# A change to a kernel

A Trainium2 kernel in raw Bass. Each change is traced through the code before it is run; then its result is given, and at the end why.

## The inputs

From the reference program:

~~~python
D_MODEL = 1024
BATCH = 1
SEQ = 256
DEPTH = 1
CHUNK = 64
EPS = 1e-6
GLA_HEADS = 4
GLA_DK = 128
GLA_DV = 128
GLA_LOWRANK = 16
GLA_TAU = 16.0
GLA_QK = GLA_HEADS * GLA_DK
GLA_V = GLA_HEADS * GLA_DV
SGU_GROUPS = 4
SGU_GROUP_DIM = 128
SGU_BLOCK = 128
SGU_W = SGU_GROUPS * SGU_GROUP_DIM
PEER_HEADS = 8
PEER_DKEY = 256
PEER_NKEYS = 128
PEER_TOPK = 16
PEER_EXPERTS = PEER_NKEYS * PEER_NKEYS
PEER_TOKEN_BLOCK = 128
IN_COLS = (GLA_QK, GLA_QK, GLA_V, GLA_V, GLA_LOWRANK, SGU_W, SGU_W, D_MODEL, D_MODEL)
IN_WIDTH = sum(IN_COLS)
GRID_W = 64
CTX_LEN = 256
RET_HEADS = 4
RET_DK = 256
RET_DV = 512
RET_CHUNK = 128
FOURIER_GROUPS = 4
FOURIER_DG = 256
D_FF = 2816
ROPE_BASE = 10000.0
N_MOD = 9
RET_QK = RET_HEADS * RET_DK
RET_V = RET_HEADS * RET_DV
FOURIER_W = FOURIER_GROUPS * FOURIER_DG
IN_COLS_2 = 2 * RET_QK + 2 * RET_V + FOURIER_W + 2 * D_MODEL
_drawn_inputs = setup_inputs
def setup_inputs(seed=0):
    out = dict(first_inputs(seed))
    for name, value in second_inputs(seed + 1).items():
        if name != "x":
            out[name + "_2"] = value
    return out
def setup_inputs(seed=0):
    import zlib
    import numpy as np
    out = dict(_drawn_inputs(seed))
    spreads = {}
    factors = {'gla_norm_g': 3.865,
     'sgu_ln_g': 6.014,
     'sgu_ln_b': 6.093,
     'sgu_b': 3.85,
     'final_g': 2.771,
     'c_ctx_2': 3.789,
     'b_ada_2': 3.154,
     'norm_ffn1_2': 8.0,
     'norm_mix_2': 8.0,
     'ret_gn_w_2': 25.823,
     'norm_ffn2_2': 31.095,
     'norm_final_2': 8.103}
    for name, (base, spread) in spreads.items():
        noise = np.random.default_rng([zlib.crc32(name.encode()), seed]).standard_normal(out[name].shape)
        drawn = base * np.exp(spread * noise) if base else spread * noise
        out[name] = __import__('jax').numpy.asarray(drawn.astype(out[name].dtype))
    for name, factor in factors.items():
        out[name] = (out[name] * factor).astype(out[name].dtype)
    return out
~~~

## The kernel

This version passes the check below. Parts that the changes do not touch are left out, as marked.

~~~python
import concourse.bass as bass
from concourse import mybir
from contextlib import ExitStack
F32 = mybir.dt.float32
F32R = mybir.dt.float32r
U32 = mybir.dt.uint32
ACT = mybir.ActivationFunctionType
ALU = mybir.AluOpType
AXX = mybir.AxisListType.X
P = 128
D = 1024
KB = D // P
T = 256
TT = T // P
EPS = 1e-6
HEADS = 4
CHUNK = 64
NCK = T // CHUNK
TAU = 16.0
PEER_HEADS, TOPK, NKEYS = 8, 16, 128
SLOTS = PEER_HEADS * TOPK
NEG = -3.0e38
FF = 2816 // P
# ... lines 24 to 33 stand in the diff
    ("feat", 28),
# ... lines 35 to 42 stand in the diff
    ("four", 8),
# ... lines 44 to 47 left out
C0, _n = {}, 0
for _name, _count in ORDER:
    C0[_name] = _n
    _n += _count
NCH = _n
# ... lines 53 to 58 left out
NCOLS = _n
# ... lines 60 to 66 stand in the diff
    def __init__(self, eng, sem, spacer=None):
        self.eng, self.sem, self.spacer, self.n, self.it, self.per = eng, sem, spacer, 0, None, 0
    def link(self, ins):
        self.n += 1
        ins.then_inc(self.sem, 1)
        self.eng.wait_ge(self.sem, at(self.n, self.per, self.it))
    def apart(self):
        self.eng.sem_inc(self.spacer, 1)
    def begin(self, it, per):
        self.it, self.per, self.start = it, per, self.n
# ... lines 77 to 79 left out
        self.it, self.per = None, 0
# ... lines 81 to 86 left out
def build(nc, a, out):
    ctx = ExitStack()
    with ctx:
        s = Sems(nc, ctx)
        base = 16512
        place = [0]
        def sb(name, shape, offset=None, dt=F32):
            size = 4
            for d in shape[1:]:
                size *= d
            if offset is None:
                offset = place[0]
            place[0] = offset + (size + 31) // 32 * 32
            return nc.alloc_sbuf_tensor_at(name, shape, dt, offset=base + offset)
        RAW = sb("RAW", [P, 4, 1024], 0)
        WH = sb("WH", [P, 4, 1024], dt=F32R)
        WL = sb("WL", [P, 4, 1024], dt=F32R)
        H = sb("H", [P, KB, T])
        XH = sb("XH", [P, KB, T], dt=F32R)
        XL = sb("XL", [P, KB, T], dt=F32R)
        AHP = place[0]
        AH = sb("AH", [P, 2, T], dt=F32R)
        AL = sb("AL", [P, 2, T], dt=F32R)
        REG = place[0]
        G = sb("G", [P, NKEYS, T])
        CL = sb("CL", [P, NCOLS])
        MOD = sb("MOD", [P, MODB, 2])
# ... lines 114 to 120 stand in the diff
        CS = sb("CS", [P, KB, 32])
        SELM = sb("SELM", [P, 2])
# ... lines 123 to 127 left out
        ALR = sb("ALR", [32, T])
# ... lines 129 to 143 left out
        LNG = sb("LNG", [P, 512])
        LNB = sb("LNB", [P, 512])
        ST6 = sb("ST6", [P, TT, 6])
        MV = sb("MV", [P, TT, 2])
        TMPM = sb("TMPM", [P, 2, T])
# ... lines 149 to 156 stand in the diff
        ML = sb("ML", [P, KB, T], dt=F32R)
        SC = sb("SC", [P, 16, TT, NKEYS], REG)
# ... lines 159 to 167 left out
        VAL = sb("VAL", [P, TT, PEER_HEADS, TOPK])
# ... lines 169 to 172 left out
        EQ = sb("EQ", [P, PEER_HEADS, TOPK, TOPK])
# ... lines 174 to 186 stand in the diff
        HX = sb("HX", [P, KB, 2 * T], 57344)
        XH2 = sb("XH2", [P, KB * 2 * T], REG, dt=F32R)
# ... lines 189 to 193 left out
        HT = sb("HT", [P, 2, 2 * T])
# ... lines 195 to 201 stand in the diff
        R3 = place[0]
# ... lines 203 to 229 left out
        ps = ctx.enter_context(nc.psum_tensor("ps", [P, 8, 512], F32))
# ... lines 231 to 237 left out
        landed = [s[f"raw_landed{j}"] for j in range(4)]
        hi_ready = s["hi_ready"]
        lo_ready = s["lo_ready"]
        chunk_done = s["chunk_done"]
        ring_evac = s["ring_evac"]
        ADA, ADA_END = C0["ada"], C0["ada"] + MODB
        def split_index(c):
            return c if c < ADA else c - MODB
        U_ALR, U_FEAT = 3, 4
# ... lines 247 to 253 stand in the diff
        block = ctx.enter_context(nc.Block())
        @block.sync
        def _(sp):
            def load(slot, c, count=0):
                sp.dma_start(RAW[:, slot, :], a["wstream"][c]).then_inc(landed[slot], 16)
            sp.dma_start(H[:, :, :], a["xT"]).then_inc(s["x_landed"], 16)
            sp.dma_start(CL[:, :], a["cols"]).then_inc(s["cols_landed"], 16)
            for c in range(4):
# ... lines 262 to 285 stand in the diff
                sp.dma_start(out[:, k, :], HX[:, k, 0:T]).then_inc(s["out_written"], 16)
# ... lines 287 to 306 stand in the diff
            pool.dma_start(IDENT2[:, :], a["ident"]).then_inc(s["tables_landed"], 16)
            pool.wait_ge(s["norm_out"], (N_FINAL + 1) * KB)
            pool.dma_start(DIST[:, :, :, :], a["dist"]).then_inc(s["tables_landed"], 16)
            pool.wait_ge(chunk_done, C0["heads"])
# ... lines 311 to 316 left out
        def _(act):
            step = Tally(act, s["act_step"])
            def split_hi(c, it=None, n=0):
                slot = c % 4
                act.wait_ge(landed[slot], at(16 * (c // 4 + 1), 4 * n, it))
                if c >= 4:
                    act.wait_ge(chunk_done, at(c - 3, n, it))
                act.activation(WH[:, slot, :], RAW[:, slot, :], ACT.Copy).then_inc(hi_ready, 1)
# ... lines 325 to 337 left out
            def norm(n, src, tmp, rms, xh, ready, shift=None):
# ... lines 339 to 342 left out
                if xh is not None:
# ... lines 344 to 350 stand in the diff
            split_hi(1)
# ... lines 352 to 354 left out
            for c in range(0, 13):
                split_hi(c + 2)
                if c in (4, 8, 12):
                    n = c // 4 - 1
                    act.wait_ge(chunk_done, c + 1)
                    act.activation((KT, VT, SV)[n][:, :, :], ps[:, 4 + 2 * (n % 2):6 + 2 * (n % 2), :],
                                   (ACT.Copy, ACT.Copy, ACT.Gelu_apprx_tanh)[n]).then_inc(s["tok_ready"], 1)
# ... lines 362 to 413 left out
            def scores(i, j, it):
                act.wait_ge(s["scores_ready"], at(j + 5, 4, it) if it is not None else i + 5)
                dst = SC[:, bass.ds(it * 4 + j, 1), :, :] if it is not None else SC[:, i:i + 1, :, :]
                act.activation(dst, ps[:, 4 + j, 0:2 * P].rearrange("p (o a k) -> p o a k", o=1, a=TT),
                               ACT.Copy).then_inc(s["sc_ready"], 1)
            act.sem_inc(s["sc_ready"], 4)
            with act.Fori(0, 3) as it:
# ... lines 421 to 424 left out
                        scores(None, j - 1, it)
# ... lines 426 to 438 stand in the diff
            act.activation(CS[:, :, 0:2], CS2[:, :, :], ACT.Silu).then_inc(s["cs_ready"], 1)
# ... lines 440 to 489 stand in the diff
            with act.Fori(0, (CTX_E - 2) // 4) as it:
# ... lines 491 to 497 stand in the diff
                    act.wait_ge(s["ctx_early"], 16)
# ... lines 499 to 501 left out
                    norm_root(N_CTX1, RMS5[:, C_])
# ... lines 503 to 517 stand in the diff
                    if ahead:
                        split_hi(c + 2, it, 4)
                        split_hi(c + 3, it, 4)
                    act.wait_ge(chunk_done, at(c + 1, 4, it))
# ... lines 522 to 525 left out
                    act.activation(dst, HT[:, f, 0:width].unsqueeze(1), ACT.Copy).then_inc(s["ffn_hi"], 1)
# ... lines 527 to 626 left out
        def _(dve):
            step = Tally(dve, s["dve_step"], s["dve_spacer"])
            def split_lo(c, it=None, n=0):
                slot = c % 4
                dve.wait_ge(hi_ready, at(split_index(c) + 1, n, it))
                dve.tensor_tensor(WL[:, slot, :], RAW[:, slot, :], WH[:, slot, :].bitcast(F32),
                                  ALU.subtract).then_inc(lo_ready, 1)
# ... lines 634 to 658 left out
            norm(N_GLA, H, TMP8, RMS[:, :], XH, XL, lambda k: col("norm1", k))
# ... lines 660 to 666 stand in the diff
                if (round_, j) == (0, 1):
# ... lines 668 to 674 left out
                elif (round_, j) == (0, 3):
                    dve.wait_ge(s["ln_ready"], 1)
                    dve.scalar_tensor_tensor(LOGA[:, :, :], ps[:, 4:6, :], 0.0, LG1[:, :, :], ALU.min,
                                             ALU.subtract).then_inc(s["loga_ready"], 1)
# ... lines 679 to 762 left out
            def top(part, first, heads, sc):
# ... lines 764 to 802 left out
                else:
# ... lines 804 to 816 left out
                    for u in range(heads):
                        h = bass.ds(first + u, 1)
                        dve.tensor_copy(VAL[:, :, h, :], CV[:, u, :, :].unsqueeze(2))
                        ins = dve.tensor_copy(CIU[:, :, h, :], CI[:, u, :, :].unsqueeze(2))
# ... lines 821 to 833 stand in the diff
                step.begin(it, 11)
# ... lines 835 to 857 left out
            dve.wait_ge(s["val_exp"], 1)
# ... lines 859 to 863 left out
            ins.then_inc(s["sel_ready"], 1)
            dve.wait_ge(s["lgd_ready"], 1)
            dve.scalar_tensor_tensor(LGD[:, 3, :], LGD[:, 0, :], 0.0, LGD[:, 2, :], ALU.min,
# ... lines 867 to 886 stand in the diff
                                         CL[:, COLS[name]:COLS[name] + KB].unsqueeze(2).to_broadcast([P, KB, 2]),
# ... lines 888 to 913 stand in the diff
            with dve.Fori(0, (CTX_E - 2) // 4) as it:
# ... lines 915 to 921 stand in the diff
# ... lines 922 to 925 left out
# ... lines 926 to 944 stand in the diff
# ... lines 945 to 947 left out
                    dve.wait_ge(chunk_done, at(c + 2, 4, it))
                    dve.wait_ge(s["ffn_silu"], at(n * FF + i0 + f + 1, 2, it))
                    dve.tensor_tensor(HT[:, f, 0:width], TA[:, f, 0:width], ps[:, 2 * f + 1, 0:width],
                                      ALU.mult).then_inc(s["ffn_prod"], 1)
                    dve.wait_ge(s["ffn_hi"], at(n * FF + i0 + f + 1, 2, it))
                    b = slice(i0 + f, i0 + f + 1) if it is None else bass.ds(it * 2 + (i0 + f), 1)
                    dve.tensor_tensor(HIDL[:, b, 0:width], HT[:, f, 0:width].unsqueeze(1),
                                      HIDH[:, b, 0:width].bitcast(F32), ALU.subtract).then_inc(s["ffn_lo"], 1)
# ... lines 956 to 1085 left out
        def _(pe):
            def split_ready(c, it=None, n=0):
                pe.wait_ge(lo_ready, at(split_index(c) + 1, n, it))
            def bank_free(u, it=None, n=4):
                if u >= 4:
                    pe.wait_ge(ring_evac, at(u - 3, n, it))
            def product(dst, wh, wl, xh, xl, start, stop, check=True):
                pe.matmul(dst, wh, xh, start=start, stop=False, skip_group_check=not check)
                pe.matmul(dst, wh, xl, start=False, stop=False, skip_group_check=not check)
                return pe.matmul(dst, wl, xh, start=False, stop=stop, skip_group_check=not check)
            def feature_chunk(c, dst, xh, xl, it=None, n=0, k0=0, start=True, stop=True, norm=None, parts=None,
                              done=True):
                split_ready(c, it, n)
                slot = c % 4
                for k in range(KB):
                    if norm is not None:
                        pe.wait_ge(s["norm_lo"], SPLIT_NORM[norm] * KB + k + 1)
                    if parts is not None:
                        pe.wait_ge(parts, k + 1)
                    w = slice(k * P, k * P + P)
                    ins = product(dst, WH[:, slot, w], WL[:, slot, w], xh[:, k0 + k, :], xl[:, k0 + k, :],
                                  start and k == 0, stop and k == KB - 1)
                if done:
                    ins.then_inc(chunk_done, 1)
            def token_chunk(c, part, bank, tiles, xh, xl, it=None, n=0):
# ... lines 1111 to 1121 left out
                ins.then_inc(chunk_done, 1)
            def norm_sum(n, tmp):
                for k in range(KB):
# ... lines 1125 to 1131 stand in the diff
                n, part = divmod(c - 1, 4)
# ... lines 1133 to 1135 left out
            pe.wait_ge(ring_evac, U_FEAT)
            def glu(round_):
                if round_ == 0:
                    pe.wait_ge(s["const_landed"], 16 * 12)
# ... lines 1140 to 1162 left out
                elif round_ == 4:
                    pe.wait_ge(s["state_ready"], 1)
                    for h in range(HEADS):
                        for c in range(NCK):
                            t0 = (h % 2) * T + c * CHUNK
# ... lines 1168 to 1174 left out
                    ins.then_inc(s["og_sum"], 1)
# ... lines 1176 to 1182 stand in the diff
                            dst = ps[:, 4 + g // 2, t0:t0 + P]
# ... lines 1184 to 1203 left out
            with pe.Fori(0, 2) as it:
                for j in range(4):
                    bank_free(U_WOUT + j, it)
                    feature_chunk(C0["wout"] + j, ps[:, (U_WOUT + j) % 4, 0:T], XH, XL, it, 4,
                                  parts=None if j else s["m_lo"])
            norm_sum(N_PEER, TMP8)
            def scores(j, it):
                pe.wait_ge(ring_evac, at(U_WQ + j + 1, 4, it))
# ... lines 1212 to 1216 left out
            pe.sem_inc(s["scores_ready"], 4)
            with pe.Fori(0, 4) as it:
                for j in range(4):
                    bank_free(U_WQ + j, it)
                    feature_chunk(C0["wq"] + j, ps[:, (U_WQ + j) % 4, 0:T], XH, XL, it, 4, norm=None if j else N_PEER)
# ... lines 1222 to 1306 stand in the diff
                    w = slice(k * P, k * P + P)
                    product(ps[:, j, C_], WH[:, (C0["up1"] + j) % 4, w], WL[:, (C0["up1"] + j) % 4, w],
                            XH2_16[:, k, C_], XL2_16[:, k, C_], k == 0, k == KB - 1)
# ... lines 1310 to 1315 stand in the diff
            context_up(2)
            context_up(3)
            def ffn(n, upc, downc, width, xh, xl):
# ... lines 1319 to 1328 left out
                def hidden(c, k, it=None, step_=4, first=False, last=False):
                    split_ready(c, it, step_)
                    kk = slice(k, k + 1) if it is None else bass.ds(it * 4 + k, 1)
# ... lines 1332 to 1446 left out
def lay_out(x):
# ... lines 1448 to 1451 left out
    def tokens(w):
        return w.reshape(4, 2, P, 512).transpose(0, 2, 1, 3).reshape(4, P, 1024)
# ... lines 1454 to 1457 left out
    parts = [features(np.concatenate([alr, np.zeros((D, P - 16), alr.dtype)], axis=1))]
    parts += [tokens(k), tokens(v), tokens(sv)]
# ... lines 1460 to 1471 stand in the diff
    def ffn(w13, w2):
# ... lines 1473 to 1496 left out
    row, column = (np.arange(T) // 64).astype(np.float32), (np.arange(T) % 64).astype(np.float32)
# ... lines 1498 to 1501 left out
    sidx = np.arange(P)
    same = sidx[:, None] // CHUNK == sidx[None, :] // CHUNK
    f = np.float32
    out = {
# ... lines 1506 to 1512 left out
        "lng": np.repeat(x["sgu_ln_g"], P, axis=0), "lnb": np.repeat(x["sgu_ln_b"], P, axis=0),
# ... lines 1514 to 1522 stand in the diff
        "rope": np.stack([np.cos(ang), np.sin(ang)], axis=1).astype(f),
# ... lines 1524 to 1542 left out
~~~

## The check

Each version is built for the chip and then run in the instruction-level simulator with its race detector on. The run must end, and the outputs must be finite and agree with the reference within bounds. A version can fail by a data race, a semaphore race, a deadlock, NaN or inf, wrong values, a read of memory that it has not written, or a refusal by the build. The simulator fills memory that was never written with NaN and refuses most reads of bytes that still belong to an earlier tile.

## Change 1, to the kernel above

~~~diff
--- before.py
+++ after.py
@@ -24,10 +24,11 @@
 RH, RV = 4, 512
 N_MOD = 9
 MODB = N_MOD * KB
-ADA1 = 10
-ADA2 = MODB // 4 - ADA1
-ADA_EXP = 6
-UNITS = T // 8 // ADA2
+PRE = 32
+PRE_ROW = NKEYS - PRE
+NE = NKEYS - PRE
+UNITS = T // 8
+ADA_UNITS = UNITS - 2
 ORDER = [
     ("alr", 1),
     ("tok", 12),
@@ -35,8 +36,9 @@
     ("branch", 8),
     ("wout", 8),
     ("wq", 16),
+    ("pre", PRE),
     ("ada", MODB),
-    ("peer", 256),
+    ("peer", 256 - PRE),
     ("up1", 2 * FF), ("down1", FF),
     ("heads", 12 * RH),
     ("gates", 16),
@@ -60,7 +62,9 @@
 N_GLA, N_PEER, N_CTX1, N_FINAL, N_FFN1, N_MIX, N_CTXMIX, N_FFN2, N_LAST = range(9)
 SPLIT_NORM = {n: i for i, n in enumerate((N_GLA, N_PEER, N_CTX1, N_FFN1, N_MIX, N_CTXMIX, N_FFN2))}
 NORM_BANK = (4, 4, 3, 4, 4, 0, 4, 4, 0)
-CTX_E = 118
+CTX_E = NE - 10
+def ada_through(n):
+    return min(MODB, (n + 1) * MODB // ADA_UNITS)
 def at(first, step, it):
     return first if it is None else it * step + first
 class Tally:
@@ -114,7 +118,7 @@
         SCG = sb("SCG", [P, 3, KB, 2])
         GH = sb("GH", [P, 2, KB, 2])
         ONES = sb("ONES", [P, P])
-        ZR = sb("ZR", [P, P])
+        IDP = sb("IDP", [P, P])
         EPSC = sb("EPSC", [P, 1])
         LGD = sb("LGD", [P, 4, 8])
         CS2 = sb("CS2", [P, KB, 2])
@@ -149,8 +153,7 @@
         MG = sb("MG", [P, KB, T])
         KEEP = REG + 131072 - 8192
         assert place[0] <= KEEP
-        IDENT = sb("IDENT", [P, P], KEEP)
-        K12T = sb("K12T", [P, 2, P])
+        K12T = sb("K12T", [P, 2, P], KEEP)
         QT = sb("QT", [P, 4, T])
         assert place[0] <= REG + 131072
         MH = sb("MH", [P, KB, T], REG + 28672, dt=F32R)
@@ -174,13 +177,10 @@
         SEL = sb("SEL", [P, 3, TT, PEER_HEADS, TOPK])
         GSUM = sb("GSUM", [P, TT, PEER_HEADS])
         IOTA16 = sb("IOTA16", [P, TOPK])
-        assert place[0] <= REG + 58368
-        MROW = sb("MROW", [P, ADA1 * 512], REG + 58368)
-        assert place[0] <= KEEP
-        OJ = sb("OJ", [P, 2, 8, P], 16384)
-        OI = sb("OI", [P, 2, 8, P])
-        MROW2 = sb("MROW2", [P, ADA2 * 512])
-        assert place[0] <= 49152
+        assert place[0] <= REG + PRE_ROW * 1024
+        OJ = [sb("OJ0", [P, 8, P], 16384 + 3 * 4096), sb("OJ1", [P, 8, P], 16384)]
+        OI = [sb("OI0", [P, 8, P], 32768 + 3 * 4096), sb("OI1", [P, 8, P], 32768)]
+        MROW = sb("MROW", [P, 2, 512], 32768 + 2 * 4096)
         SLT = sb("SLT", [P, 3, T], AHP)
         IOTA = sb("IOTA", [P, P])
         assert place[0] <= REG
@@ -195,7 +195,8 @@
         TMP16 = sb("TMP16", [P, KB, 2 * T], R2)
         RMS5 = sb("RMS5", [P, 2 * T])
         CTX = sb("CTX", [P, KB, T])
-        assert place[0] <= REG + 65536
+        POUT = sb("POUT", [P, TT, D], REG + 102400)
+        assert place[0] <= REG + 131072
         YRH = sb("YRH", [P, 16, T], R2, dt=F32R)
         YRL = sb("YRL", [P, 16, T], dt=F32R)
         GS = sb("GS", [P, 16, T])
@@ -247,7 +248,8 @@
         U_BRANCH = U_FEAT + 28
         U_WOUT = U_BRANCH + 8
         U_WQ = U_WOUT + 8
-        U_GATES = U_WQ + 16
+        U_PRE = U_WQ + 16
+        U_GATES = U_PRE + PRE
         U_PROJ = U_GATES + 16
         U_WOUT2 = U_PROJ + 8
         U_END = U_WOUT2 + 8
@@ -262,24 +264,24 @@
                 load(c, c)
             for dst, name in ((WA2[:, :], "wa2b"), (UM[:, :], "umat"),
                               (BONES[:, :], "bones"), (WST[:, :, :], "wsT"), (BS[:, :], "bs"),
-                              (LNG[:, :], "lng"), (LNB[:, :], "lnb"), (IDENT[:, :], "ident"),
+                              (LNG[:, :], "lng"), (LNB[:, :], "lnb"), (SELM[:, :], "selm"),
                               (K12T[:, :, :], "k12T"), (CS2[:, :, :], "cT"), (LGD[:, 0, :], "decays"),
-                              (SELM[:, :], "selm")):
+                              (IDP[:, :], "ident")):
                 sp.dma_start(dst, a[name]).then_inc(s["const_landed"], 16)
-            with sp.Fori(0, 18) as it:
+            with sp.Fori(0, ADA // 4) as it:
                 for j in range(4):
                     sp.wait_ge(lo_ready, at(j + 1, 4, it))
                     load(j, it * 4 + (j + 4))
-            sp.wait_ge(lo_ready, 73)
-            load(0, 76)
+            sp.wait_ge(lo_ready, ADA)
+            load(0, ADA + 3)
             with sp.Fori(0, MODB // 4) as it:
                 for j in range(4):
-                    sp.wait_ge(chunk_done, at(74 + j, 4, it))
-                    load((77 + j) % 4, it * 4 + (77 + j))
-            with sp.Fori(0, (NCH - 149) // 4) as it:
-                for j in range(4):
-                    sp.wait_ge(lo_ready, at(149 + j - 3 - MODB, 4, it))
-                    load((149 + j) % 4, it * 4 + (149 + j))
+                    sp.wait_ge(chunk_done, at(ADA + 1 + j, 4, it))
+                    load((ADA + 4 + j) % 4, it * 4 + (ADA + 4 + j))
+            with sp.Fori(0, (NCH - ADA_END - 4) // 4) as it:
+                for j in range(4):
+                    sp.wait_ge(lo_ready, at(ADA_END + 4 + j - 3 - MODB, 4, it))
+                    load((ADA_END + 4 + j) % 4, it * 4 + (ADA_END + 4 + j))
             for half in range(2):
                 k = slice(half * KB // 2, half * KB // 2 + KB // 2)
                 sp.wait_ge(s["norm_out"], 8 * KB + k.stop)
@@ -287,20 +289,23 @@
             sp.wait_ge(s["out_written"], 32)
         @block.gpsimd
         def _(pool):
-            for n, (dst, value) in enumerate(((ONES, 1.0), (ZR, 0.0), (EPSC, EPS), (ALR, 1.0))):
+            for n, (dst, value) in enumerate(((ONES, 1.0), (EPSC, EPS), (ALR, 1.0))):
                 pool.memset(dst[:, :], value).then_inc(s["pool_consts"], 1)
                 pool.wait_ge(s["pool_consts"], n + 1)
             pool.wait_ge(s["const_landed"], 16 * 12)
             pool.memset(WST[64:128, :, 0:64], 0.0).then_inc(s["pool_consts"], 1)
-            pool.wait_ge(s["pool_consts"], 5)
-            pool.memset(CS[:, :, :], 0.0).then_inc(s["cs_zeroed"], 1)
             pool.wait_ge(ring_evac, U_WOUT)
             pool.iota(IOTA16[:, :], [[1, TOPK]], 0, 0, allow_small_or_imprecise_dtypes=True).then_inc(s["iota_ready"], 1)
             pool.wait_ge(s["iota_ready"], 1)
-            pool.wait_ge(chunk_done, ADA)
             pool.iota(IOTA[:, :], [[1, P]], 0, 0, allow_small_or_imprecise_dtypes=True).then_inc(s["iota_ready"], 1)
-            pool.wait_ge(s["iota_ready"], 2)
-            pool.wait_ge(chunk_done, C0["peer"] + 3 + 2 * 63 + 1)
+            pool.wait_ge(s["pool_consts"], 4)
+            pool.memset(CS[:, :, :], 0.0).then_inc(s["cs_zeroed"], 1)
+            pool.wait_ge(lo_ready, C0["wq"] + 2)
+            for c in range(C0["wq"] + 2, ADA):
+                pool.wait_ge(hi_ready, c + 1)
+                pool.tensor_tensor(WL[:, c % 4, :], RAW[:, c % 4, :], WH[:, c % 4, :].bitcast(F32),
+                                   ALU.subtract).then_inc(lo_ready, 1)
+            pool.wait_ge(chunk_done, C0["peer"] + PRE + 3 + 2 * 63 + 1)
             pool.dma_start(CTX[:, :, :], a["ctxT"]).then_inc(s["ctx_early"], 16)
             pool.wait_ge(chunk_done, C0["up1"])
             pool.dma_start(HX[:, :, T:2 * T], a["ctxT"]).then_inc(s["ctx_landed"], 16)
@@ -344,7 +349,7 @@
                     for k in range(KB):
                         norm_round(n, k, tmp, xh, shift)
             act.wait_ge(s["x_landed"], 16)
-            act.wait_ge(s["pool_consts"], 4)
+            act.wait_ge(s["pool_consts"], 3)
             for k in range(KB):
                 norm_square(N_GLA, k, H, TMP8)
             split_hi(0)
@@ -426,13 +431,13 @@
                 scores(None, 3, it)
             for j in range(4):
                 c = C0["wq"] + 12 + j
-                if c + 2 < ADA:
-                    split_hi(c + 2)
+                split_hi(c + 2)
                 act.wait_ge(chunk_done, c + 1)
                 act.wait_ge(s["scores_ready"], 13 + j)
                 act.activation(QT[:, j, :], ps[:, (U_WQ + j) % 4, 0:T], ACT.Copy).then_inc(ring_evac, 1)
                 if j:
                     scores(11 + j, j - 1, None)
+            split_hi(C0["pre"] + 2)
             scores(15, 3, None)
             act.wait_ge(s["const_landed"], 16 * 12)
             act.wait_ge(s["cs_zeroed"], 1)
@@ -440,50 +445,71 @@
             step.link(act.activation(LGD[:, 1, :], LGD[:, 0, :], ACT.Abs))
             step.link(act.activation(LGD[:, 1, :], LGD[:, 1, :], ACT.Exp, scale=-1.0))
             act.activation(LGD[:, 2, :], LGD[:, 1, :], ACT.Ln, bias=ONES[:, 0:1]).then_inc(s["lgd_ready"], 1)
-            act.sem_inc(s["mrow_ready"], 2)
-            def mod_rows(g, it=None):
-                act.wait_ge(chunk_done, at(ADA + 4 * g + 4, 8, it))
-                dst = MROW[:, g * 512:g * 512 + 512] if it is None else MROW[:, bass.ds(it * 1024 + 512 * g, 512)]
-                act.activation(dst, ps[:, 6 + g % 2, :], ACT.Copy).then_inc(s["mrow_ready"], 1)
-            with act.Fori(0, ADA_EXP // 2) as it:
-                for q in range(2):
-                    mod_rows(q, it)
-            act.wait_ge(s["vals_ready"], 1)
-            act.activation(VAL[:, :, :, :], VAL[:, :, :, :], ACT.Exp).then_inc(s["val_exp"], 1)
-            for g in range(ADA_EXP, ADA1):
-                mod_rows(g)
-            act.wait_ge(s["slots_turned"], 1)
-            act.activation(SLT[:, 0:2, :], ps[:, 4, :].rearrange("p (a t) -> p a t", t=T), ACT.Copy)
-            act.activation(SLT[:, 2, :], ps[:, 5, 0:T], ACT.Copy).then_inc(s["slots_ready"], 1)
+            for i in range(PRE):
+                c = C0["pre"] + i
+                if i and c + 2 < ADA:
+                    split_hi(c + 2)
+                act.wait_ge(chunk_done, c + 1)
+                act.activation(G[:, PRE_ROW + i, :], ps[:, (U_PRE + i) % 4, 0:T],
+                               ACT.Gelu_apprx_tanh).then_inc(ring_evac, 1)
+                if i == 20:
+                    act.wait_ge(s["vals_ready"], 1)
+                    act.activation(VAL[:, :, :, :], VAL[:, :, :, :], ACT.Exp).then_inc(s["val_exp"], 1)
+                if i == PRE - 5:
+                    act.wait_ge(s["slots_turned"], 1)
+                    act.activation(SLT[:, 0:2, :], ps[:, 4, :].rearrange("p (a t) -> p a t", t=T), ACT.Copy)
+                    act.activation(SLT[:, 2, :], ps[:, 5, 0:T], ACT.Copy).then_inc(s["slots_ready"], 1)
             act.sem_inc(s["g_ready"], 2)
-            for n in range(T // 8):
+            done = 0
+            for n in range(UNITS):
                 act.wait_ge(s["onehot_used"], n + 3)
-                act.activation(G[:, :, 8 * n:8 * n + 8],
-                               ps[:, 2 * (n % 2):2 * (n % 2) + 2, :].rearrange("p b (t i) -> p i (b t)", t=4),
+                act.activation(G[:, 0:PRE_ROW, 8 * n:8 * n + 8],
+                               ps[:, 2 * (n % 2):2 * (n % 2) + 2, :].rearrange("p b (t i) -> p i (b t)", t=4)[:, 0:PRE_ROW, :],
                                ACT.Copy).then_inc(s["g_ready"], 1)
-                if n % UNITS == UNITS - 1:
-                    it = n // UNITS
-                    act.wait_ge(chunk_done, ADA + 4 * ADA1 + 4 * it + 4)
-                    act.activation(MROW2[:, it * 512:it * 512 + 512], ps[:, 6, :], ACT.Copy).then_inc(s["mrow_ready"], 1)
+                while done < MODB // 4 and ada_through(n) >= 4 * done + 4:
+                    act.wait_ge(chunk_done, ADA + 4 * done + 4)
+                    if done >= 2:
+                        act.wait_ge(s["row_turned"], done - 1)
+                    act.activation(MROW[:, done % 2, :], ps[:, 6 + done % 2, :], ACT.Copy).then_inc(s["mrow_ready"], 1)
+                    done += 1
             PC = C0["peer"]
+            PQ = PC + PRE
+            def pre_hi(i, it=None):
+                if it is not None or i >= 2:
+                    act.wait_ge(chunk_done, at(PC + 2 + i - 2 + 1, 4, it))
+                src = G[:, PRE_ROW + i, :] if it is None else G[:, bass.ds(it * 4 + (PRE_ROW + i), 1), :]
+                dst = AH[:, i % 2, :] if it is None else AH[:, i % 2, :].unsqueeze(1)
+                act.activation(dst, src, ACT.Copy).then_inc(s["a_hi"], 1)
             def expert_hi(e, it=None):
                 act.wait_ge(s["gated_ready"], at(e + 1, 4, it))
-                if it is not None or e >= 2:
-                    act.wait_ge(chunk_done, at(PC + 3 + 2 * (e - 2) + 1, 8, it))
+                act.wait_ge(chunk_done, at(PQ + 3 + 2 * (e - 2) + 1, 8, it) if e >= 2 else PQ + e + 1)
                 src = G[:, e, :] if it is None else G[:, bass.ds(it * 4 + e, 1), :]
                 dst = AH[:, e % 2, :] if it is None else AH[:, e % 2, :].unsqueeze(1)
                 act.activation(dst, src, ACT.Copy).then_inc(s["a_hi"], 1)
             for c in range(4):
                 split_hi(PC + c)
+            act.wait_ge(s["gm_ready"], UNITS + 2)
+            pre_hi(0)
             act.wait_ge(chunk_done, PC + 1)
             act.activation(ps[:, 0, 0:T], ps[:, 0, 0:T], ACT.Gelu_apprx_tanh).then_inc(s["gelu_ready"], 1)
-            expert_hi(0)
+            split_hi(PC + 4)
+            pre_hi(1)
+            with act.Fori(0, PRE // 4 - 1) as it:
+                for i in range(1, 5):
+                    split_hi(PC + 4 + i, it, 4)
+                    pre_hi(i + 1, it)
+            for i in range(PRE - 3, PRE):
+                split_hi(PC + 4 + i)
+                if i < PRE - 1:
+                    pre_hi(i + 1)
+                else:
+                    expert_hi(0)
             def pair(e, it=None):
-                split_hi(PC + 4 + 2 * e, it, 8)
-                act.wait_ge(chunk_done, at(PC + (2 * e if e else 1) + 1, 8, it))
+                split_hi(PQ + 4 + 2 * e, it, 8)
+                act.wait_ge(chunk_done, at(PQ + 2 * e + 1, 8, it) if e else PC + 2)
                 act.activation(ps[:, (e + 1) % 4, 0:T], ps[:, (e + 1) % 4, 0:T],
                                ACT.Gelu_apprx_tanh).then_inc(s["gelu_ready"], 1)
-                split_hi(PC + 5 + 2 * e, it, 8)
+                split_hi(PQ + 5 + 2 * e, it, 8)
                 expert_hi(e + 1, it)
             for e in range(2):
                 pair(e)
@@ -491,7 +517,7 @@
                 for e in range(2, 6):
                     pair(e, it)
             tmp_c, xh_c = TMP16[:, :, C_], XH2_16[:, :, C_]
-            for e in range(CTX_E, 126):
+            for e in range(CTX_E, NE - 2):
                 pair(e)
                 i = e - CTX_E
                 if i < 2:
@@ -503,15 +529,17 @@
                 elif i in (5, 6):
                     for k in range(4 * (i - 5), 4 * (i - 5) + 4):
                         norm_round(N_CTX1, k, tmp_c, xh_c, lambda k: MOD[:, k, 1:2])
-            split_hi(PC + 256)
-            act.wait_ge(chunk_done, PC + 2 * 126 + 1)
-            act.activation(ps[:, 127 % 4, 0:T], ps[:, 127 % 4, 0:T],
+            split_hi(C0["up1"])
+            act.wait_ge(chunk_done, PQ + 2 * (NE - 2) + 1)
+            act.activation(ps[:, (NE - 1) % 4, 0:T], ps[:, (NE - 1) % 4, 0:T],
                            ACT.Gelu_apprx_tanh).then_inc(s["gelu_ready"], 1)
-            expert_hi(127)
-            split_hi(PC + 257)
+            expert_hi(NE - 1)
+            split_hi(C0["up1"] + 1)
+            act.wait_ge(chunk_done, C0["up1"])
+            act.activation(POUT[:, 0, :].rearrange("p (h d) -> p h d", h=2), ps[:, 4:6, :], ACT.Copy).then_inc(s["pout_act"], 1)
             norm(N_FINAL, H, TMP16[:, :, X_], RMS5[:, X_], None, (s["peer_added"], lambda k: k // 2 + 1))
-            split_hi(PC + 258)
-            split_hi(PC + 259)
+            split_hi(C0["up1"] + 2)
+            split_hi(C0["up1"] + 3)
             def ffn(n, up, down, width):
                 def up_block(f, i0, it=None, ahead=True):
                     c = up + 2 * (i0 + f)
@@ -660,7 +688,7 @@
             for c in range(0, 13):
                 split_lo(c + 2)
                 if c == 0:
-                    dve.wait_ge(s["pool_consts"], 5)
+                    dve.wait_ge(s["pool_consts"], 4)
                     dve.wait_ge(chunk_done, 1)
                     dve.tensor_copy(ALR[0:16, :], ps[0:16, 3, 0:T]).then_inc(ring_evac, U_FEAT)
             def glu(round_, j):
@@ -821,13 +849,9 @@
                     step.link(ins)
             with dve.Fori(0, 3) as it:
                 step.begin(it, 11)
-                for j in range(4):
-                    split_lo(C0["wq"] + j + 2, it, 4)
-                    if j:
-                        top(j - 1, it, 1, it * 2 + 2)
+                for part in range(3):
+                    top(part, it, 1, it * 2 + 2)
                 step.end(3)
-            split_lo(ADA - 2)
-            split_lo(ADA - 1)
             for part in range(3):
                 top(part, 3, 1, 8)
             with dve.Fori(0, (PEER_HEADS - 4) // 2) as it:
@@ -867,20 +891,58 @@
                                      ALU.subtract).then_inc(s["lgd_done"], 1)
             dve.wait_ge(s["slots_ready"], 1)
             dve.wait_ge(s["iota_ready"], 2)
-            for n in range(T // 8):
-                q = n % 2
-                dve.wait_ge(s["onehot_used"], n + 1)
+            wide = [P, 8, P]
+            def onehots(n):
+                q, tok = n % 2, slice(8 * n, 8 * n + 8)
+                if n < 2:
+                    dve.wait_ge(chunk_done, ADA - 1 + n)
+                else:
+                    dve.wait_ge(s["onehot_used"], n + 1)
+                dve.tensor_tensor(OJ[q][:, :, :], IOTA[:, :].unsqueeze(1).to_broadcast(wide),
+                                  SLT[:, 1, tok].unsqueeze(2).to_broadcast(wide), ALU.is_equal)
                 for t in range(8):
-                    tok = slice(8 * n + t, 8 * n + t + 1)
-                    dve.tensor_scalar(OJ[:, q, t, :], IOTA[:, :], SLT[:, 1, tok], None, ALU.is_equal)
-                    ins = dve.tensor_scalar(OI[:, q, t, :], IOTA[:, :], SLT[:, 0, tok], SLT[:, 2, tok],
+                    own = slice(8 * n + t, 8 * n + t + 1)
+                    ins = dve.tensor_scalar(OI[q][:, t, :], IOTA[:, :], SLT[:, 0, own], SLT[:, 2, own],
                                             ALU.is_equal, ALU.mult)
                 ins.then_inc(s["onehot_ready"], 1)
-            dve.wait_ge(s["mod_turned"], 1)
+            def gated_rows(n):
+                dve.wait_ge(s["g_ready"], n + 3)
+                g = G[:, PRE_ROW:NKEYS, 8 * n:8 * n + 8]
+                rows = ps[:, 2 * (n % 2):2 * (n % 2) + 2, :].rearrange("p b (t i) -> p i (b t)", t=4)
+                dve.tensor_tensor(g, rows[:, PRE_ROW:NKEYS, :], g, ALU.mult).then_inc(s["gm_ready"], 1)
+            dve.sem_inc(s["gm_ready"], 2)
+            onehots(0)
+            dve.wait_ge(ring_evac, U_GATES)
+            for n in range(UNITS):
+                if n + 1 < UNITS:
+                    onehots(n + 1)
+                gated_rows(n)
+            PC = C0["peer"]
+            dve.wait_ge(lo_ready, ADA)
+            split_lo(PC)
+            dve.wait_ge(s["row_turned"], MODB // 4)
             bada = CL[:, COLS["bada"]:COLS["bada"] + MODB].unsqueeze(2).to_broadcast([P, MODB, 2])
-            step.link(dve.tensor_tensor(MOD[:, :, :], ps[:, 7, 0:2 * MODB].rearrange("p (m c) -> p m c", c=2),
+            step.link(dve.tensor_tensor(MOD[:, :, :], ps[:, 5, T:T + 2 * MODB].rearrange("p (m c) -> p m c", c=2),
                                         bada, ALU.add))
             dve.sem_inc(s["mod_ready"], 1)
+            for c in range(1, 4):
+                split_lo(PC + c)
+            PQ = PC + PRE
+            def expert(e, it=None):
+                q = e % 4
+                dve.wait_ge(s["gelu_ready"], at(e + 1, 4, it))
+                g = G[:, e:e + 1, :] if it is None else G[:, bass.ds(it * 4 + e, 1), :]
+                dve.tensor_tensor(g, ps[:, q, 0:T].unsqueeze(1), g, ALU.mult).then_inc(s["gated_ready"], 1)
+            def row_lo(p, row, it=None):
+                g = G[:, row:row + 1, :] if it is None else G[:, bass.ds(it * 4 + row, 1), :]
+                dve.wait_ge(s["a_hi"], at(p + 1, 4, it))
+                dve.tensor_tensor(AL[:, p % 2:p % 2 + 1, :], g, AH[:, p % 2:p % 2 + 1, :].bitcast(F32),
+                                  ALU.subtract).then_inc(s["a_lo"], 1)
+            def pre_lo(i, it=None):
+                row_lo(i, PRE_ROW + i, it)
+            def expert_lo(e, it=None):
+                row_lo(PRE + e, e, it)
+            pre_lo(0)
             for n, name in enumerate(("ffn1", "mix", "ffn2")):
                 sc = MOD[:, 24 * n + 8:24 * n + 16, :]
                 dve.scalar_tensor_tensor(SCG[:, n, :, :], sc, 1.0,
@@ -888,26 +950,23 @@
                                          ALU.add, ALU.mult)
             dve.tensor_scalar(GH[:, 0, :, :], MOD[:, 16:24, :], 0.5, None, ALU.mult)
             step.link(dve.tensor_scalar(GH[:, 1, :, :], MOD[:, 64:72, :], 0.5, None, ALU.mult))
-            PC = C0["peer"]
-            def expert(e, it=None):
-                q = e % 4
-                dve.wait_ge(s["gelu_ready"], at(e + 1, 4, it))
-                g = G[:, e:e + 1, :] if it is None else G[:, bass.ds(it * 4 + e, 1), :]
-                dve.tensor_tensor(g, ps[:, q, 0:T].unsqueeze(1), g, ALU.mult).then_inc(s["gated_ready"], 1)
-            def expert_lo(e, it=None):
-                g = G[:, e:e + 1, :] if it is None else G[:, bass.ds(it * 4 + e, 1), :]
-                dve.wait_ge(s["a_hi"], at(e + 1, 4, it))
-                dve.tensor_tensor(AL[:, e % 2:e % 2 + 1, :], g, AH[:, e % 2:e % 2 + 1, :].bitcast(F32),
-                                  ALU.subtract).then_inc(s["a_lo"], 1)
-            for c in range(4):
-                split_lo(PC + c)
-            dve.wait_ge(s["g_ready"], T // 8 + 2)
+            split_lo(PC + 4)
+            pre_lo(1)
+            with dve.Fori(0, PRE // 4 - 1) as it:
+                for i in range(1, 5):
+                    split_lo(PC + 4 + i, it, 4)
+                    pre_lo(i + 1, it)
+            for i in range(PRE - 3, PRE):
+                split_lo(PC + 4 + i)
+                if i < PRE - 1:
+                    pre_lo(i + 1)
+            dve.wait_ge(s["g_ready"], UNITS + 2)
             expert(0)
             expert_lo(0)
             def pair(e, it=None):
-                split_lo(PC + 4 + 2 * e, it, 8)
+                split_lo(PQ + 4 + 2 * e, it, 8)
                 expert(e + 1, it)
-                split_lo(PC + 5 + 2 * e, it, 8)
+                split_lo(PQ + 5 + 2 * e, it, 8)
                 expert_lo(e + 1, it)
             for e in range(2):
                 pair(e)
@@ -915,7 +974,7 @@
                 for e in range(2, 6):
                     pair(e, it)
             tmp_c = TMP16[:, :, C_]
-            for e in range(CTX_E, 126):
+            for e in range(CTX_E, NE - 2):
                 pair(e)
                 i = e - CTX_E
                 if i == 3:
@@ -926,19 +985,21 @@
                 elif i in (6, 7):
                     for k in range(4 * (i - 6), 4 * (i - 6) + 4):
                         norm_rest(N_CTX1, k, tmp_c, XH2_16[:, :, C_], XL2_16[:, :, C_], lambda k: MOD[:, k, 1:2])
-            split_lo(PC + 256)
-            expert(127)
-            expert_lo(127)
-            split_lo(PC + 257)
+            split_lo(C0["up1"])
+            expert(NE - 1)
+            expert_lo(NE - 1)
+            split_lo(C0["up1"] + 1)
             dve.sem_inc(s["ffn_prod"], 2)
             dve.wait_ge(chunk_done, C0["up1"])
+            dve.tensor_copy(POUT[:, 1, :].rearrange("p (h d) -> p h d", h=2), ps[:, 6:8, :]).then_inc(s["pout_dve"], 1)
+            dve.wait_ge(s["pout_turned"], 1)
             for b in range(4):
                 hb = H[:, 2 * b:2 * b + 2, :]
                 dve.tensor_tensor(hb, hb, ps[:, 4 + b, :].rearrange("p (g t) -> p g t", t=T),
                                   ALU.add).then_inc(s["peer_added"], 1)
             norm(N_FINAL, H, HX[:, :, X_], RMS5[:, X_], None, None, lambda k: col("final", k))
-            split_lo(PC + 258)
-            split_lo(PC + 259)
+            split_lo(C0["up1"] + 2)
+            split_lo(C0["up1"] + 3)
             def ffn(n, up, down, width):
                 def up_block(f, i0, it=None, ahead=True):
                     c = up + 2 * (i0 + f)
@@ -1125,7 +1186,7 @@
                     pe.wait_ge(s["norm_sq"], n * KB + k + 1)
                     ins = pe.matmul(ps[:, NORM_BANK[n], 0:T], ONES[:, :], tmp[:, k, :], start=(k == 0), stop=(k == KB - 1))
                 ins.then_inc(s["norm_sum"], 1)
-            pe.wait_ge(s["pool_consts"], 4)
+            pe.wait_ge(s["pool_consts"], 3)
             norm_sum(N_GLA, TMP8)
             feature_chunk(0, ps[:, 3, 0:T], XH, XL, norm=N_GLA)
             for c in range(1, 13):
@@ -1176,7 +1237,7 @@
                 elif round_ == 6:
                     pe.wait_ge(s["vn_ready"], 1)
                     pe.wait_ge(s["og_ready"], 1)
-                    pe.wait_ge(s["pool_consts"], 5)
+                    pe.wait_ge(s["pool_consts"], 4)
                     for g in range(4):
                         for nb in range(TT):
                             t0 = (g % 2) * T + nb * P
@@ -1222,85 +1283,103 @@
                     if j:
                         scores(j - 1, it)
                 scores(3, it)
-            pe.wait_ge(s["cs_ready"], 1)
+            def pre_up(i, it=None):
+                bank_free(U_PRE + i, it)
+                feature_chunk(C0["pre"] + i, ps[:, (U_PRE + i) % 4, 0:T], XH, XL, it, 4)
+            with pe.Fori(0, PRE // 4 - 1) as it:
+                for i in range(4):
+                    pre_up(i, it)
             pe.wait_ge(s["sc_ready"], 16 + 4)
-            def mod_chunk(c, j, bank, it=None, n=0):
-                pe.wait_ge(landed[c % 4], at(16 * (c // 4 + 1), 4 * n, it))
+            pe.wait_ge(s["sel_ready"], 1)
+            for n in range(3):
+                for tt in range(TT):
+                    ins = pe.transpose(ps[:, 4 + n // 2, (n % 2) * T + tt * P:(n % 2) * T + tt * P + P],
+                                       SEL[:, n, tt, :, :].rearrange("p h k -> p (h k)"), IDP[:, :])
+            ins.then_inc(s["slots_turned"], 1)
+            for i in range(PRE - 4, PRE):
+                pre_up(i)
+            def mod_chunk(i):
+                c, bank = ADA + i, 6 + (i // 4) % 2
+                pe.wait_ge(landed[c % 4], 16 * (c // 4 + 1))
                 for kk in range(2):
-                    k = 2 * j + kk
+                    k = 2 * (i % 4) + kk
                     rows = slice(32 * (k % 4), 32 * (k % 4) + 32)
                     ins = pe.matmul(ps[rows, bank, :], CS[:, k, :], RAW[:, c % 4, kk * 512:kk * 512 + 512],
                                     start=(k < 4), stop=(k >= 4))
                 ins.then_inc(chunk_done, 1)
-            def turn_rows(rows, m0, count):
-                for i in range(count):
-                    m = m0 + i
-                    ins = pe.matmul(ps[:, 7, 2 * m:2 * m + 2], rows[:, i * P:i * P + P], SELM[:, :], start=True, stop=True)
+            def turn_row(g):
+                pe.wait_ge(s["mrow_ready"], g + 1)
+                for i in range(4):
+                    m = T + 2 * (4 * g + i)
+                    ins = pe.matmul(ps[:, 5, m:m + 2], MROW[:, g % 2, i * P:i * P + P], SELM[:, :], start=True, stop=True)
+                ins.then_inc(s["row_turned"], 1)
                 return ins
-            with pe.Fori(0, ADA1 // 2) as it:
-                for q in range(2):
-                    pe.wait_ge(s["mrow_ready"], at(q + 1, 2, it))
-                    for j in range(4):
-                        mod_chunk(ADA + 4 * q + j, j, 6 + q, it, 8)
-            pe.wait_ge(s["mrow_ready"], ADA1 + 2)
-            turn_rows(MROW, 0, 4 * ADA1)
-            pe.wait_ge(s["sel_ready"], 1)
-            for n in range(3):
-                for tt in range(TT):
-                    ins = pe.transpose(ps[:, 4 + n // 2, (n % 2) * T + tt * P:(n % 2) * T + tt * P + P],
-                                       SEL[:, n, tt, :, :].rearrange("p h k -> p (h k)"), IDENT[:, :])
-            ins.then_inc(s["slots_turned"], 1)
+            pe.wait_ge(s["cs_ready"], 1)
+            pe.wait_ge(s["const_landed"], 16 * 12)
+            pe.wait_ge(ring_evac, U_GATES)
             pe.sem_inc(s["onehot_used"], 2)
-            for n in range(T // 8):
-                q, it = n % 2, n // UNITS
+            done = 0
+            for n in range(UNITS):
+                q = n % 2
                 pe.wait_ge(s["onehot_ready"], n + 1)
                 pe.wait_ge(s["g_ready"], n + 1)
+                pe.wait_ge(s["gm_ready"], n + 1)
                 for t in range(8):
-                    ins = pe.matmul(ps[:, 2 * q + t // 4, (t % 4) * P:(t % 4) * P + P], OJ[:, q, t, :],
-                                    OI[:, q, t, :], start=True, stop=True)
+                    ins = pe.matmul(ps[:, 2 * q + t // 4, (t % 4) * P:(t % 4) * P + P], OJ[q][:, t, :], OI[q][:, t, :],
+                                    start=True, stop=True)
                 ins.then_inc(s["onehot_used"], 1)
-                if n % UNITS == 0:
-                    pe.wait_ge(s["mrow_ready"], ADA1 + 2 + it)
-                mod_chunk(ADA + 4 * ADA1 + n, n % UNITS, 6)
-            pe.wait_ge(s["mrow_ready"], MODB // 4 + 2)
-            turn_rows(MROW2, 4 * ADA1, 4 * ADA2).then_inc(s["mod_turned"], 1)
+                while done < ada_through(n):
+                    if done >= 8 and done % 4 == 0:
+                        pe.wait_ge(s["mrow_ready"], done // 4 - 1)
+                    mod_chunk(done)
+                    done += 1
+                    if done >= 6 and done % 4 == 2:
+                        turn_row(done // 4 - 1)
+            turn_row(MODB // 4 - 1)
             PC = C0["peer"]
             def up(e, c, it=None):
                 feature_chunk(c, ps[:, e % 4, 0:T], XH, XL, it, 8)
-            def down(e, c, it=None, last=False):
-                split_ready(c, it, 8)
-                pe.wait_ge(s["a_lo"], at(e + 1, 4, it))
-                for m in range(KB):
-                    w = slice(m * P, m * P + P)
-                    ins = product(ps[:, 4 + m // 2, (m % 2) * T:(m % 2) * T + T], WH[:, c % 4, w], WL[:, c % 4, w],
-                                  AH[:, e % 2, :], AL[:, e % 2, :], False, last, check=False)
+            def down(e, p, c, it=None, n=8, first=False, last=False):
+                split_ready(c, it, n)
+                pe.wait_ge(s["a_lo"], at(p + 1, 4, it))
+                for tt in range(TT):
+                    for half in range(2):
+                        t, d = slice(tt * P, tt * P + P), slice(half * 512, half * 512 + 512)
+                        dst = ps[:, 4 + 2 * tt + half, :]
+                        pe.matmul(dst, AH[:, e % 2, t], WH[:, c % 4, d], start=first, stop=False)
+                        pe.matmul(dst, AL[:, e % 2, t], WH[:, c % 4, d], start=False, stop=False)
+                        ins = pe.matmul(dst, AH[:, e % 2, t], WL[:, c % 4, d], start=False, stop=last)
                 ins.then_inc(chunk_done, 1)
-            pe.wait_ge(s["g_ready"], T // 8 + 2)
+            PQ = PC + PRE
+            pe.wait_ge(s["g_ready"], UNITS + 2)
+            pe.wait_ge(s["gm_ready"], UNITS + 2)
             up(0, PC)
             up(1, PC + 1)
             pe.wait_ge(s["mod_ready"], 1)
-            for b in range(4):
-                for i in range(4):
-                    pe.matmul(ps[:, 4 + b, i * P:i * P + P], ZR[0:1, :], ONES[0:1, :], start=(i == 0), stop=False,
-                              skip_group_check=True)
+            down(0, 0, PC + 2, first=True)
+            with pe.Fori(0, PRE // 4 - 1) as it:
+                for i in range(1, 5):
+                    down(i, i, PC + 2 + i, it, 4)
+            for i in range(PRE - 3, PRE):
+                down(i, i, PC + 2 + i)
             def pair(e, it=None):
                 if e >= 2:
                     pe.wait_ge(s["gated_ready"], at(e - 1, 4, it))
-                up(e + 2, PC + 2 + 2 * e, it)
-                down(e, PC + 3 + 2 * e, it)
+                up(e + 2, PQ + 2 + 2 * e, it)
+                down(e, PRE + e, PQ + 3 + 2 * e, it)
             for e in range(2):
                 pair(e)
             with pe.Fori(0, (CTX_E - 2) // 4) as it:
                 for e in range(2, 6):
                     pair(e, it)
-            for e in range(CTX_E, 126):
+            for e in range(CTX_E, NE - 2):
                 if e == CTX_E + 3:
                     pe.wait_ge(s["norm_rms"], N_CTX1 + 1)
                 pair(e)
                 if e == CTX_E + 1:
                     norm_sum(N_CTX1, TMP16[:, :, C_])
-            down(126, PC + 254)
-            down(127, PC + 255, last=True)
+            down(NE - 2, NKEYS - 2, C0["up1"] - 2)
+            down(NE - 1, NKEYS - 1, C0["up1"] - 1, last=True)
             def context_up(j):
                 split_ready(C0["up1"] + j)
                 for k in range(KB):
@@ -1310,6 +1389,13 @@
             pe.wait_ge(s["ffn_prod"], 2)
             pe.wait_ge(s["norm_lo"], (SPLIT_NORM[N_CTX1] + 1) * KB)
             context_up(0)
+            pe.wait_ge(s["pout_act"], 1)
+            pe.wait_ge(s["pout_dve"], 1)
+            for m in range(KB):
+                for tt in range(TT):
+                    t0 = (m % 2) * T + tt * P
+                    ins = pe.transpose(ps[:, 4 + m // 2, t0:t0 + P], POUT[:, tt, m * P:m * P + P], IDP[:, :])
+            ins.then_inc(s["pout_turned"], 1)
             norm_sum(N_FINAL, TMP16[:, :, X_])
             context_up(1)
             norm_sum(N_FFN1, TMP16[:, :, X_])
@@ -1460,12 +1546,13 @@
     parts += [features(np.concatenate([q, r, su, ga, gb], axis=1))]
     parts += [features(np.concatenate([x["w_branch_a"][0], x["w_branch_b"][0]], axis=0)), features(x["w_out"][0])]
     parts += [features(x["peer_wq"][0])]
-    parts += [tokens(x["w_ada_2"][0][:, n:n + 512]) for n in range(0, N_MOD * D, 512)]
     up = features(x["peer_u"][0].T)
     down = x["peer_v"][0].reshape(P, P, D)
-    order = [up[0:1], up[1:2]]
-    for e in range(P):
-        if e + 2 < P:
+    parts += [up[PRE_ROW:NKEYS]]
+    parts += [tokens(x["w_ada_2"][0][:, n:n + 512]) for n in range(0, N_MOD * D, 512)]
+    order = [up[0:1], up[1:2], down[PRE_ROW:NKEYS]]
+    for e in range(NE):
+        if e + 2 < NE:
             order.append(up[e + 2:e + 3])
         order.append(down[e:e + 1])
     parts += order
@@ -1514,9 +1601,9 @@
         "k12T": np.stack([x["peer_k1"][0].T, x["peer_k2"][0].T], axis=1),
         "cT": np.stack([vec(x["c_2"][0]), vec(x["c_ctx_2"])], axis=2),
         "decays": np.repeat(np.concatenate([x["decay_fwd_2"], x["decay_bwd_2"]], axis=1), P, axis=0),
-        "selm": ((sidx[:, None] % 32) == np.arange(2)[None, :]).astype(f),
         "umat": ((sidx[:, None] > sidx[None, :]) & same).astype(f) / f(TAU),
         "bones": (sidx[:, None] // CHUNK == np.arange(2)[None, :]).astype(f) / f(TAU),
+        "selm": ((sidx[:, None] % 32) == np.arange(2)[None, :]).astype(f),
         "ident": np.eye(P, dtype=f),
         "dist": np.stack([fwd, bwd], axis=1).astype(f),
         "mask": np.stack([i >= j, j >= i], axis=1).astype(f),
~~~

### Trace

1. The hunks, in order.
- Constants: PRE=32, PRE_ROW=NE=96, UNITS=32, ADA_UNITS=30, CTX_E=86; ORDER gains "pre". C0: wq 57, pre 73, ADA 105, ADA_END=PC=177, PQ=209, up1=177+224=401.
- SBUF: ZR becomes IDP; IDENT goes; K12T sits at KEEP; OJ, OI and MROW alias WH and WL slots; POUT is at REG+102400.
- U_PRE=64, U_GATES=96.
- sp: constants reordered; load loops and their lo_ready and chunk_done waits recounted.
- pool: one memset fewer; IOTA no longer waits for chunk_done ≥ ADA; pool writes WL and raises lo_ready for chunks 59..104.
- act: pool_consts 3; more split_hi; pre loop into G rows 96..127; MROW copies; pre_hi; POUT copy.
- dve: pool_consts 4; split_lo removed from the top loop; onehots, gated_rows; MOD from bank 5; pre_lo; POUT copy.
- pe: pre_up, transposes with IDP, mod_chunk, turn_row, token-major down, POUT transposes.
- lay_out: stream order follows ORDER.

2. pool_consts. The three memsets give 3 and WST gives 4. The act, pe and dve waits are each lowered by one, so they match.

3. The sp ring. The first loop runs 105//4=26 trips and loads chunks 4..107, chunk c after lo_ready ≥ c-3. Then `load(0, ADA + 3)` loads 108 after lo_ready ≥ 105, the split of 104. The ada loop loads 109..180; chunk 109 waits chunk_done ≥ 106, which is chunk 105 done, in the same slot 1. The last loop starts at 181 with lo_ready ≥ 106 = split_index(177)+1. The old count (NCH-149)/4 becomes (NCH-181)/4 with NCH unchanged, still whole because 32 divides by 4. The ring is consistent.

4. lo_ready handover. Pool waits `lo_ready ≥ 59`, meaning DVE has split chunks up to 58; the removed loop began at wq+2=59. Pool raises it to 105. DVE waits `lo_ready, ADA` before `split_lo(PC)`, which gives 106. WL slot reuse is covered by hi_ready ≥ c+1, behind act's `chunk_done ≥ c-3`. Operands are all SBUF. Consecutive pool subtractions use different slots.

5. Act splits against PE. The wq tail splits 71..74, then 75. Pre trip i≥1 splits 75+i up to 104 (i=29). hi_ready reaches 105, and PC=177 has split_index 105, so it takes increment 106. At i=20 act needs vals_ready, which comes from DVE's top, which needs only sc_ready. PE's sel_ready wait comes after pre 27; act at i=27 waits chunk_done ≥ 101, then slots_turned. PE's transposes need only sel_ready and sc_ready ≥ 20. No cycle forms.

6. G rows 96..127 against K12T and QT. KEEP is REG+122880, row 120; QT covers rows 121..124. Act writes these rows at i=24..28, long after `scores(15, 3, None)` waited scores_ready ≥ 20. The assert keeps SC through IOTA16 below row 96.

7. OJ, OI and MROW aliases. WH starts at 16384 and WL at 32768, 4096 bytes per slot. OJ0 and OI0 are slot 3, last used by chunk 103; `chunk_done ≥ 104` at n=0 covers it. OJ1 and OI1 are slot 0, chunk 104; chunk_done ≥ 105 covers it. MROW is WL slot 2; its first write waits chunk_done ≥ 109. Later, `split_hi(177)` to `split_hi(180)` wait chunk_done ≥ 174..177. These chunks follow all one-hot matmuls on PE, because ada_through(29)=72 puts chunks 175 and 176 in unit 29, before units 30 and 31. That sentence contradicts itself: chunk_done ≥ 177 is met before units 30 and 31 run.

8. Correction of step 7. Act issues `split_hi(PC + c)` only after its unit loop, whose n=31 trip waits `onehot_used ≥ 34`, the completion of unit 31. So the WH writes to slots 3 and 0 are ordered after the OJ reads. DVE's `split_lo` waits hi_ready, so the OI slots are ordered too. WL slot 2 (chunk 179) is split after `row_turned ≥ 18`, which covers MROW.

9. Mod chunks. ada_through gives 2, 4, 7, 9. turn_row(0) fires at done=6 (unit 2) and waits mrow_ready ≥ 1, which act raises at n=1. turn_row(16) fires at done=70, and row 17 after the loop. Bank reuse at done=8 waits mrow_ready ≥ 1; MROW reuse waits row_turned ≥ done-1. The bank 5 writes follow mrow_ready, which act raises after its SLT read. Banks 6 and 7 are first read by act after chunk_done ≥ 109.

10. Units and banks 0..3. PE waits `ring_evac ≥ 96` before unit 0. gated_rows(n) waits `g_ready ≥ n+3`, so act's read of the bank finishes before DVE's. PE's unit n waits gm_ready ≥ n+1, which is gated_rows(n-2). The shapes [P,32,8] agree and only one input is in PSUM. Act's writes to G rows 0..95 overlay SEL and SC, behind onehot_used, slots_ready and sel_ready.

11. IOTA and SLT. AHP = 49152+3·8192 = 73728; AH and AL fill 73728..77824, and REG=77824. SLT is 3072 bytes at AHP, so IOTA lies at 76800..77312, inside AL slot 1 (76800..77824). The removed wait chunk_done ≥ ADA held the iota back; it now runs after `ring_evac ≥ U_WOUT`. Does any instruction touch AH or AL between wout and the pre phase? No printed line does: wout, wq and pre use XH and XL. The earlier phases are left out. Later, `pre_lo(1)` writes AL slot 1 over IOTA. It waits a_hi ≥ 2, and `pre_hi(0)` waited `gm_ready ≥ 34`, so the DVE one-hot reads are complete. The same wait covers AH over SLT.

12. Down phase. down(i) is chunk 179+i and gives chunk_done 180+i; `pre_hi(i)` waits PC+i+1 = 178+i, which is down(i-2). expert_hi(0) waits 210 (down 30) and expert_hi(1) waits 211 (down 31). a_hi for expert 0 is 33 = PRE+1. Act at i=31 splits chunk 212 after chunk_done ≥ 209; PE's down(31) needs lo_ready ≥ 139 and a_lo ≥ 32. Gelu 1 comes in pair(0) at chunk_done ≥ 179; bank 1 is rewritten by up(5) after gated_ready ≥ 2. (86-2)/4=21 is whole. Each `dst` is a full bank with start=first on its first matmul, so the Trainium skill's PSUM page rule on clearing written-bits per bank is met. The first down waits mod_ready for bank 5; banks 6 and 7 are covered by turn_row(17)'s mrow_ready ≥ 18.

13. POUT. It spans rows 100..107 of G, read last by pre_lo(11); the writes wait chunk_done ≥ 401. The assert now follows POUT. CTX loads at chunk_done ≥ 339, which is down(63), the same expert as before, so rows below 64 are free. Act reads banks 4..5 and DVE banks 6..7. The transposes wait pout_act and pout_dve, and DVE's adds wait pout_turned. `norm_sum(N_FINAL)` rewrites bank 4 after norm_sq, behind peer_added. Whether left-out tensors overlap POUT cannot be seen.

14. Weighing. Every printed count resolves, and no certain fault appears. The riskiest new accesses are the OJ, OI and MROW aliases over the weight slots, closed by `chunk_done, ADA - 1 + n`, `onehot_used ≥ 34` and `row_turned`. Next is the early IOTA write inside AL, which no printed reader crosses. If anything fails, a data race is likeliest. The forecast is a pass.

Verdict before the run: it passes the check (chance of passing: 66 in 100).

### Result

The version passed the check.

## Why change 1 passed

A near version failed with a data race:

~~~text
PsumBankConflict: PSUM bank conflict (core 0): DVE READ(ps) and the earlier PE WRITE(ps) both use PSUM bank 5, partitions 0-31, and nothing orders them: the earlier instruction is PE instruction #2964 and engine DVE is only synchronized with PE instructions through #2960.
Prior Instruction I-7186 :  PE Matmult out=[dt.float32@ps_set+2958:[[4096, 128], [1, 2]]] in=[dt.float32@SELM_68_set:[[2, 128], [1, 2]], dt.float32@MROW_121_set+896:[[1024, 128], [1, 128]]] start_tensor_calc=True stop_tensor_calc=True tile_size=(128, 128) tile_position=(0, 0)  update:S[row_turned]++1
[cut]
~~~

From that version to this one:

~~~diff
--- before.py
+++ after.py
@@ -921,5 +921,5 @@
             dve.wait_ge(lo_ready, ADA)
             split_lo(PC)
-            dve.wait_ge(s["mod_turned"], 1)
+            dve.wait_ge(s["row_turned"], MODB // 4)
             bada = CL[:, COLS["bada"]:COLS["bada"] + MODB].unsqueeze(2).to_broadcast([P, MODB, 2])
             step.link(dve.tensor_tensor(MOD[:, :, :], ps[:, 5, T:T + 2 * MODB].rearrange("p (m c) -> p m c", c=2),
@@ -1337,5 +1337,4 @@
                         turn_row(done // 4 - 1)
             turn_row(MODB // 4 - 1)
-            pe.sem_inc(s["mod_turned"], 1)
             PC = C0["peer"]
             def up(e, c, it=None):
~~~

The new read of `ps[:, 5, T:T + 2 * MODB]` into MOD is the fragile place. PE's `turn_row` writes those columns; its last matmul carries `ins.then_inc(s["row_turned"], 1)`. DVE waits `row_turned` ≥ `MODB // 4` = 18, reached only when `turn_row(17)` completes. The Trainium skill's page "TensorE: Matmul & The Clock Gate" states that matmuls complete in program order, so one increment on the last matmul covers all four.

The near version waited on `mod_turned`, raised by `pe.sem_inc(s["mod_turned"], 1)` after the last `turn_row`. The deciding rule is in the Trainium skill's page "PSUM — Partial Sum Buffer": an increment made by the sequencer can fire once earlier matmuls are dispatched, so the increment belongs on the matmul.

The message agrees. DVE is synchronized through #2960 only, the conflicting write is #2964, four PE instructions later, and it carries `update:S[row_turned]++1`. Its offset 2958 = 5·512 + 398, and 398 = T + 2·(4·17 + 3). `MROW_121_set+896` is slot 1 (512) plus 3·128. The DVE read is likely the MOD add. On a chip this could give stale or colliding reads of bank 5 (not run).

The kernel before the change was safe because `mod_turned` rode on the matmul through `turn_rows(...).then_inc`.

The trace in hindsight. The forecast was right, but no step checked the place the near run exposes: DVE's read of bank 5 into MOD. Step 8 quotes the deciding wait, `row_turned ≥ 18`, only as cover for MROW; steps 9 and 12 treat bank 5 only for the turn writes and the first down.

Step 7 is false in "These chunks follow all one-hot matmuls on PE": chunk 176 is issued in unit 29, before units 30 and 31. Step 8 corrected it with `onehot_used ≥ 34`. Step 8 is itself false in "WL slot 2 (chunk 179)": 179 % 4 = 3, so slot 2 belongs to chunk 178. Its `split_lo` also follows the `row_turned` wait, so the cover for MROW holds.

Steps 11 (earlier users of AL under IOTA) and 13 (tensors overlapping POUT) rested on left-out lines; the pass settles both for the simulator only.

To carry over. When a change moves a read of a PSUM bank that matmuls fill, and the reader waits on an increment from PE, trace the reader's wait back to its increment and check that it is attached to the last matmul or a later one with `then_inc`, or to a drain, with the full count, not raised by a trailing `sem_inc` on the PE queue with no wait or drain before it.
